# A change to a kernel

A Trainium2 kernel in Tile. Each change is traced through the code before it is run; then its result is given, and at the end why.

## The inputs

From the reference program:

~~~python
D_MODEL = 1024
BATCH = 1
SEQ = 256
DEPTH = 1
GRID_W = 64
N_MEM = 256
EPS = 1e-6
ATT_HEADS = 8
ATT_KV_HEADS = 2
ATT_HEAD_DIM = 64
ATT_WIDTH = ATT_HEADS * ATT_HEAD_DIM
KV_WIDTH = ATT_KV_HEADS * ATT_HEAD_DIM
ROPE_THETA = 10000.0
Q_BLOCK = 128
SGU_GROUPS = 4
SGU_WIDTH = 512
SGU_GROUP_CH = SGU_WIDTH // SGU_GROUPS
SGU_CHUNK = 128
IN_COLS = ATT_WIDTH + 2 * KV_WIDTH + 2 * SGU_WIDTH + 2 * D_MODEL
X_HEADS = 4
X_HEAD_DIM = 128
X_WIDTH = X_HEADS * X_HEAD_DIM
N_GROUPS = 4
EXPERTS_PER_GROUP = 4
N_EXPERTS = N_GROUPS * EXPERTS_PER_GROUP
TOP_K = 2
D_EXPERT = 512
DEPTH_2 = 2
N_MIXERS = 4
HEADS_PER_GROUP = 4
GROUP_WIDTH = D_MODEL // N_MIXERS
HD = GROUP_WIDTH // HEADS_PER_GROUP
MIX_WIDTH = N_MIXERS * GROUP_WIDTH
NSA_HEADS = HEADS_PER_GROUP
NSA_CMP_LEN = 32
NSA_CMP_STRIDE = 16
NSA_CMP_HIDDEN = 4 * HD
NSA_SEL_LEN = 64
NSA_TOPK = 16
NSA_WINDOW = 512
DIFF_HEADS = HEADS_PER_GROUP
DIFF_QK_DIM = HD // 2
DIFF_V_DIM = HD
GLA_HEADS = HEADS_PER_GROUP
HG_DK = HD
def setup_inputs(seed=0):
    out = dict(first_inputs(seed))
    for name, value in second_inputs(seed + 1).items():
        if name != "x":
            out[name + "_2"] = value
    return out
def setup_inputs(seed=0):
    import zlib
    import numpy as np
    out = dict(_drawn_inputs(seed))
    spreads = {}
    factors = {'nsa_qk_gain_2': 3.591,
     'diff_qk_gain_2': 3.562,
     'gla_norm_2': 2.947,
     'hgrn_norm_2': 3.634,
     'ple_norm_2': 19.249,
     'diff_lambda_2': 2.776,
     'diff_norm_2': 4.055}
    for name, (base, spread) in spreads.items():
        noise = np.random.default_rng([zlib.crc32(name.encode()), seed]).standard_normal(out[name].shape)
        drawn = base * np.exp(spread * noise) if base else spread * noise
        out[name] = __import__('jax').numpy.asarray(drawn.astype(out[name].dtype))
    for name, factor in factors.items():
        out[name] = (out[name] * factor).astype(out[name].dtype)
    return out
~~~

## The kernel

This version passes the check below. Parts that the changes do not touch are left out, as marked.

~~~python
import math
from contextlib import ExitStack, contextmanager
from functools import partial
from types import SimpleNamespace
import numpy as np
import concourse.bass as bass
import concourse.tile as tile
from concourse import mybir
from concourse._compat import with_exitstack
F32 = mybir.dt.float32
F32R = mybir.dt.float32r
BF16 = mybir.dt.bfloat16
# ... lines 13 to 30 left out
def _constants():
# ... lines 32 to 42 left out
    c["ahead"] = np.broadcast_to(np.where(np.arange(8) == 0, f(1000), f(0)), (128, 8))
# ... lines 44 to 87 left out
_ORDER2 = (
    "si di0 di1 gi nr sn ga dn s0 qk lq su l s1 s2 l64 c0 l32 dv l16 s3 d0 lv0 d1 d2 og0 c1 l8 l4 lv1 l2 og1 "
    "c2 l1 d3 l128 do c3 l0 m0 m1 lo m2 a0 e0 m3 a1 a2 b0 e1 b1 a3 e2 b2 e3 b3")
_TURN = (("u", 0), ("h", 1), ("v", 0), ("s", 2), ("d", 1))
MIX1 = dict(t8=3, t4=5, g8=2, e4=4, early=("rows", "qk", "sq", "w_sT", "v", "k_z", "g8", "e4", "tmp2"))
MIX2 = dict(t8=3, g3=3, g2=2, f4=2, qn=1, early=("at", "g3", "ld", "zg", "zh", "gqt", "gkt", "gb", "k2", "vsw", "nk_t", "nq_t", "hid", "cbl", "hv", "sm"))
_QPERM = np.concatenate([np.arange(h * 64, h * 64 + 64) for p in range(4) for h in (p, p + 4)])
def _layout(i):
# ... lines 96 to 118 left out
    gu = np.stack([i["w_gate"][0], i["w_up"][0]], 1).reshape(16, 2, 2, 4, 128, 512)
    a["w_gu1"] = gu.transpose(0, 1, 2, 4, 3, 5)
# ... lines 121 to 147 left out
    gu = np.stack([i["moe_w_gate_2"][0], i["moe_w_up_2"][0]], 1).reshape(8, 2, 2, 4, 128, 7, 512)
    a["w_gu2"] = gu.transpose(0, 5, 1, 2, 4, 3, 6)
# ... lines 150 to 162 left out
    def tile(self, shape, dt, name, tag=None, **k):
        return (self.first if (tag or name) in self.early else self.rest).tile(shape, dt, name=name, tag=tag or name, **k)
class _Prog:
    def __init__(self, ctx, tc, io, dump):
# ... lines 167 to 170 left out
        self.base = pool("raw", 4)
        self.raws = [self.base] * 4
        self.hls = self.hl = [pool("hl", 4)] * 4
        self.turn_of = self.turn_hl = 0
        self.ahead, self.once = [], []
        self.rs_ins = None
        self.sp = None
# ... lines 178 to 182 left out
        self.psD, self.psL = _Banks(pairs[0]), _Banks(pairs[1])
        self.psG = _Banks(ones[0], pairs[2], ones[1], pairs[2])
        self.psS, self.psO = _Banks(pairs[2], pairs[2], ones[0]), _Banks(ones[1])
        self.consts = self.cp.tile([128, _CW], F32, name="consts")
        self.ident = self.c("ident")
        self.x = self.cp.tile([128, 2, D], F32, name="xres")
# ... lines 189 to 194 stand in the diff
        nc.vector.memset(self.neghalf, -0.5)
        self.still = self.cp.tile([128, 128], BF16, name="still")
        nc.vector.memset(self.still, 0.0)
        self.mm_ins = None
        self.w_r = [self.cp.tile([128, 8, n], F32, name=f"w_r{n}") for n in (20, 8)]
        self.b_r = self.cp.tile([128, 20], F32, name="b_r")
        self.junk = self.cp.tile([128, D], BF16, name="junk")
    @contextmanager
    def phase(self, name, hl, raw=0, early=(), whole=False, **counts):
        self.counts = counts
        with ExitStack() as ctx:
            pool = lambda n, bufs: ctx.enter_context(self.tc.tile_pool(name=name + n, bufs=bufs))
            first, dead = self.raws, early and pool("_e", 2)
            if raw:
                self.raws = [pool("_r", raw)] * raw + first
            if whole:
                self.raws = self.raws + self.hls
            if hl:
                self.hl = self.hls + [pool("_w", hl)] * hl
            self.sp = _Tiles(early, dead, pool("", 2))
            self.turn_of = self.turn_hl = 0
            yield
            self.raws, self.hl = first, self.hls
        self.sp = None
# ... lines 219 to 224 left out
    def t8(self, name, dt=F32):
        return self.sp.tile([128, 2048], dt, name=name, tag="t8", bufs=self.counts["t8"])
# ... lines 227 to 229 left out
        return self.sp.tile(shape, dt, name=name, tag=tag, bufs=self.counts[tag])
    def bank(self, pool, name):
        return pool.take(name)
    def load(self, ap, cols=2048):
        if self.ahead:
            return self.ahead.pop(0)
        if self.turn_of == len(self.raws) and self.once:
            w = self.once.pop(0)
            self.nc.sync.dma_start(w[:, :cols], ap)
            return w
        w = self.raws[self.turn_of % len(self.raws)].tile([128, 2048], F32, name="raw")
# ... lines 241 to 254 left out
    def load_ahead(self, *aps):
        for ap in aps:
            w = self.base.tile([128, 2048], F32, name="raw")
            self.nc.sync.dma_start(w[:, :ap.shape[1]], ap)
            self.ahead.append(w)
    def split(self, src):
        nc = self.nc
        pool = self.hl[self.turn_hl % len(self.hl)]
        self.turn_hl += 1
        n = src.shape[1]
        wh = pool.tile([128, 1024], F32R, name="wh")[:, :n]
        wl = pool.tile([128, 1024], F32R, name="wl")[:, :n]
        hi = nc.scalar.copy(wh, src)
# ... lines 268 to 283 stand in the diff
                continue
            self.tc.add_manual_dep(i.ins, to.ins.name, mybir.DependencyInfo(
                mybir.DependencyClass.NoSync, mybir.DependencyReason.DATA), reason="issue order")
    def mm3(self, out, lhs, rhs, first, last):
        nc = self.nc
        nc.tensor.matmul(out, lhs[0], rhs[1], start=first, stop=False)
        nc.tensor.matmul(out, lhs[1], rhs[0], start=False, stop=False)
        self.mm_ins = nc.tensor.matmul(out, lhs[0], rhs[0], start=False, stop=last)
    def warm(self, n):
        ps = self.bank(self.psC, "ps_w")
        for _ in range(n):
            ins = self.nc.tensor.matmul(ps, self.still, self.still[:, None, :].to_broadcast([128, 4, 128]), start=True, stop=True)
            self.behind((ins,), (self.mm_ins,))
# ... lines 297 to 302 left out
    def rsqrt(self, dst, src, mul, add, n, pool=False):
# ... lines 304 to 317 left out
    def zero(self, t, to=0.0):
        self.behind((self.nc.gpsimd.memset(t, to),), (self.rs_ins,))
    def squares(self, c, n, ts=(0, 1)):
        w = D // n
        for t in ts:
            ins = self.nc.scalar.activation(self.junk[:, :w], self.x[:, t, c * w:(c + 1) * w], AF.Square,
                                            accum_out=self.ss[:, t, c:c + 1])
        self.ss_n = n
        return ins
# ... lines 327 to 330 left out
    def scale_by(self, x, rs):
        nc = self.nc
        xs = self.t8("xs").rearrange("p (t d) -> p t d", t=2)
# ... lines 334 to 338 left out
    def sum_x(self):
        if not self.ss_n:
            for c in range(4):
                self.squares(c, 4)
# ... lines 343 to 356 left out
    def split_evac(self, hi, lo, src, scale=None):
        nc = self.nc
        if scale is None:
            return nc.scalar.copy(hi, src), nc.vector.tensor_tensor(lo, src, hi.bitcast(F32), op=ALU.subtract)
        return (nc.scalar.activation(hi, src, AF.Identity, scale=scale),
                nc.vector.scalar_tensor_tensor(lo, src, scale, hi.bitcast(F32), op0=ALU.mult, op1=ALU.subtract))
    def transposed(self, xs, gain, pool=None, tag="t8"):
        nc = self.nc
        hi, lo = (self.tn(tag, "xt" + n, [128, 8, 256], F32R) for n in "hl")
        pool = pool or self.psA
        for k2 in range(4):
# ... lines 368 to 372 left out
            for k in range(2):
                kk = 2 * k2 + k
                ins = self.split_evac(hi[:, kk], lo[:, kk], ps[:, k], gain[:, kk:kk + 1])
        self.gates, self.tr_ins = [()] * 2 + [ins] * 8, ins
        return hi, lo
    def part_out(self, w, ps, xt, k0, n, g, first, last):
        nc = self.nc
        for t in range(2):
            for k in range(n):
                self.mm3(ps[:, t], [a[:, k0 + k, t * 128:(t + 1) * 128] for a in xt],
                         [a[:, k * 256:(k + 1) * 256] for a in w], first and k + t == 0, last and t == 1 and k + 1 == n)
        if last:
            xs = self.x[:, :, g * 256:(g + 1) * 256]
            nc.vector.tensor_tensor(xs, xs, ps, op=ALU.add)
            self.squares(g, 4)
    def turned(self, src, name, pool):
        ps = self.bank(pool, name).rearrange("p (c t) -> p c t", c=2)
# ... lines 390 to 393 left out
    def attend(self, sc):
# ... lines 395 to 404 left out
        ps = self.turned(lambda c, t: pr[:, t, c * 128:(c + 1) * 128], "ps_p", self.psS)
        p_t = self.sp.tile([128, 2, 256], F32, name="p_t", bufs=4)
        nc.scalar.copy(p_t, ps)
        return p_t
    def mixer1(self):
# ... lines 410 to 425 left out
        def mem_norm():
            mem = self.t8("mem").rearrange("p (t d) -> p t d", t=2)
# ... lines 428 to 432 left out
        def cross_k(g):
            if g == 0:
                v.ck_t = self.t4("ck_t", [128, 4, 256])
            nc.scalar.copy(v.ck_t[:, 2 * g:2 * g + 2], cols_of(v.mt, io["w_ckv"][g], "ps_ck"))
        def cross_v(g):
            if g == 0:
                v.cv = self.t4("cv", [128, 2, 512])
            nc.scalar.copy(v.cv[:, :, g * 256:(g + 1) * 256], rows_of(v.mt, io["w_ckv"][2 + g], "ps_cv"))
# ... lines 441 to 456 left out
        def qkv(g):
# ... lines 458 to 460 left out
            if g < 2:
                nc.scalar.copy(v.qk[:, :, g * 256:(g + 1) * 256], ps)
            else:
                nc.scalar.copy(v.qk[:, :, 512:640], ps[:, :, :128])
                nc.scalar.copy(v.v, ps[:, :, 128:])
# ... lines 466 to 489 left out
        def rotate():
            qk = v.qk
            ssq = self.sp.tile([128, 2, 10], F32, name="ssq")
            for t in range(2):
                sq = self.sp.tile([128, 10, 64], F32, name="sq", bufs=1)
                nc.scalar.activation(sq.rearrange("p h d -> p (h d)"), qk[:, t], AF.Square)
                nc.vector.tensor_reduce(ssq[:, t], sq, axis=AX.X, op=ALU.add)
# ... lines 497 to 500 left out
            for t in range(2):
                sq = self.sp.tile([128, 10, 64], F32, name="sq", bufs=1)
                for n, h0, h1 in (("q", 0, 8), ("k", 8, 10)):
                    ct, st = v.tab[n]
                    sh = [128, h1 - h0, 32]
                    for e in range(2):
                        nc.gpsimd.tensor_tensor(sq[:, h0:h1, e::2], qk4[:, t, h0:h1, 1 - e::2],
# ... lines 508 to 510 left out
                nc.vector.tensor_tensor(qk4[:, t], qk4[:, t], sq, op=ALU.add)
# ... lines 512 to 524 left out
        def head(h):
# ... lines 526 to 533 left out
            if h == 1:
                v.ot = [self.t4("o" + a, [128, 4, 256], F32R) for a in "hl"]
# ... lines 536 to 540 left out
            self.split_evac(v.ot[0][:, p], v.ot[1][:, p], o)
        def unit_mix(g2):
            if g2 == 0:
                v.st = [self.tn("e4", "s" + a, [128, 4, 256], F32R) for a in "hl"]
# ... lines 545 to 558 left out
            self.split_evac(v.st[0][:, sl], v.st[1][:, sl], tmp)
        def gate(g):
            if g == 0:
                v.gates = [self.tn("g8", "gates", [128, 2048]).rearrange("p (m a t) -> p m a t", m=4, a=2) for _ in range(2)]
            nc.scalar.activation(v.gates[g % 4 // 2][:, 2 * (g % 2):2 * (g % 2) + 2, g // 4], cols_of(v.xt, w_in[7 + g], "ps_g"),
                                 AF.Tanh, scale=0.5)
        def merge(mm):
            g, m = divmod(mm, 4)
            if mm == 0:
                v.mg = [self.t8("mg" + a, F32R).rearrange("p (k t) -> p k t", k=8) for a in "hl"]
# ... lines 569 to 574 left out
            nc.vector.scalar_tensor_tensor(tmp, v.gates[g][:, m], 1.0, ps, op0=ALU.add, op1=ALU.mult)
            nc.vector.tensor_tensor(tmp[:, 0], tmp[:, 0], tmp[:, 1], op=ALU.add)
            nc.scalar.activation(v.mg[0][:, mm], tmp[:, 0], AF.Copy, scale=0.5)
            nc.vector.scalar_tensor_tensor(v.mg[1][:, mm], tmp[:, 0], 0.5, v.mg[0][:, mm].bitcast(F32),
                                           op0=ALU.mult, op1=ALU.subtract)
        def out(g, i):
            if i == 0:
# ... lines 582 to 584 left out
                v.out.append((w, self.bank(self.psA, "ps_r").rearrange("p (t c) -> p t c", t=2)))
# ... lines 586 to 590 left out
        def cross_q(g):
            if g == 0:
                v.q_t = self.t4("q_t", [128, 4, 256])
                v.ot = [self.t4("o" + a, [128, 4, 256], F32R) for a in "hl"]
            nc.scalar.mul(v.q_t[:, 2 * g:2 * g + 2], cols_of(v.xt, io["w_cq"][g], "ps_cq"), 128 ** -0.5)
        def cross_head(h):
# ... lines 597 to 603 left out
            self.split_evac(v.ot[0][:, h], v.ot[1][:, h], o)
        def cross_out(i):
# ... lines 606 to 608 left out
            for g in range(2):
                w = self.split(v.wc[g][:, i * 1024:(i + 1) * 1024])
                for t in range(2):
# ... lines 612 to 614 left out
                    if i == 1:
                        xs = self.x[:, t, g * 512:(g + 1) * 512]
                        nc.vector.tensor_tensor(xs, xs, v.pc[g][t], op=ALU.add)
                        self.squares(g, 2, (t,))
# ... lines 619 to 643 left out
    def logits(self, gain, wr, n, xt):
# ... lines 645 to 647 left out
        for k2 in range(4):
            ps = self.turned(lambda c, t: self.x[:, t, (2 * k2 + c) * 128:(2 * k2 + c + 1) * 128], "ps_tr", self.psA)
            self.xt_ins = (
                nc.scalar.activation(xt[:, 2 * k2], ps[:, 0], AF.Identity, scale=gain[:, 2 * k2:2 * k2 + 1]),
                nc.vector.tensor_scalar(xt[:, 2 * k2 + 1], ps[:, 1], gain[:, 2 * k2 + 1:2 * k2 + 2], None, op0=ALU.mult))
# ... lines 653 to 658 left out
    def fill(self, n=1):
        for _ in range(n):
            if self.side:
                self.side.pop(0)()
# ... lines 663 to 695 left out
        ps = self.bank(self.psC, "ps_rk")[:, :2 * n].rearrange("p (t n) -> p t n", t=2)
        before = self.c("before").bitcast(BF16)
# ... lines 698 to 703 left out
    def split_rows(self, rs):
# ... lines 705 to 707 left out
        for t in range(2):
            for c in range(2):
                sl = slice(c * 512, (c + 1) * 512)
                hi = nc.scalar.activation(h[:, t, sl], self.x[:, t, sl], AF.Copy, scale=rs[:, t:t + 1])
                if t + c == 0:
                    self.behind((hi,), self.xt_ins)
        def low(t, c, last=None):
            sl = slice(c * 512, (c + 1) * 512)
            ins = nc.vector.scalar_tensor_tensor(l[:, t, sl], self.x[:, t, sl], rs[:, t:t + 1], h[:, t, sl].bitcast(F32),
                                                 op0=ALU.mult, op1=ALU.subtract)
            self.behind((ins,), (last,))
            return ins
        return (h, l), low, hi
    def gate_splits(self, rows, low, ev):
        self.last_ev = ev[7]
        self.gates = [(rows, low), (rows, ev[0][1]), (rows, ev[2][1]), (ev[1][0], ev[4][1]), (ev[4][0], ev[6][1]), ev[7]]
    def tokens_of(self, mask, n):
        ps = self.bank(self.psC, "ps_ct")[:, :n]
        for t in range(2):
            self.nc.tensor.matmul(ps, self.c("before").bitcast(BF16)[:, 128:], mask[:, t], start=t == 0, stop=t == 1)
# ... lines 728 to 735 left out
    def overflow(self, flag, parts, gain, comb, past, n, nf, gu, down):
        nc, tc = self.nc, self.tc
        over = self.small("over", 2, n)
        nc.vector.scalar_tensor_tensor(over, past[0], past[1], comb, op0=ALU.is_gt, op1=ALU.mult)
        some = nc.values_load(flag[0:1, 0:1])
        raws, self.raws, ahead, self.ahead = self.raws, [r for r in self.raws if r not in (self.base, self.hls[0])], self.ahead, []
        with tc.If(some > 0):
            idr = self.sp.tile([128, 128], F32R, name="idr", bufs=1)
            nc.vector.tensor_copy(idr, self.ident)
            xt = self.t8("xo").rearrange("p (k t) -> p k t", k=8)
            for k in range(8):
# ... lines 747 to 751 left out
                nc.scalar.activation(xt[:, k], ps, AF.Identity, scale=gain[:, k:k + 1])
# ... lines 753 to 755 left out
            with tc.For_i(0, n, 1) as e:
# ... lines 757 to 759 left out
                for f in range(nf):
                    acc = []
                    for a, pool in ((0, self.psB), (1, self.psC)):
                        self.turn_of = 0
                        w = [self.load(gu(e, f, a, c)).rearrange("p (k c) -> p k c", k=4) for c in range(2)]
# ... lines 765 to 769 left out
                        acc.append(pss)
                    ht = self.t8("hto")[:, :1024].rearrange("p (k t) -> p k t", k=4)
                    for m in range(2):
                        sl = slice(2 * m, 2 * m + 2)
                        nc.scalar.activation(ht[:, sl], acc[0][m], AF.Silu)
                        nc.vector.tensor_tensor(ht[:, sl], ht[:, sl], acc[1][m], op=ALU.mult)
                    for c in range(2):
                        w = self.load(down(e, f, c))
                        for q, k, h, r in self.down_parts(w, nf, c):
                            for t in range(2):
                                nc.tensor.matmul(y[2 * t + h], ht[:, k, t * 128:(t + 1) * 128], r,
                                                 start=f == 0 and k == 0, stop=f == nf - 1 and k == 3)
                for t in range(2):
                    for c in range(2):
                        xo = self.x[:, t, c * 512:(c + 1) * 512]
                        nc.vector.scalar_tensor_tensor(xo, y[2 * t + c], oc[:, t:t + 1], xo, op0=ALU.mult, op1=ALU.add)
            for c in range(2):
                self.squares(c, 2)
        self.raws, self.ahead = raws, ahead
# ... lines 789 to 792 left out
    def moe1(self):
        nc, io = self.nc, self.io
        gain = self.gcols[:, 3]
        rs = self.rstd_x()
        self.once = [self.t8("x_t")]
        ps = self.logits(gain, self.w_r[0], 20, self.once[0])
# ... lines 799 to 810 left out
        for t in range(2):
            ins = nc.vector.scalar_tensor_tensor(groups(mask)[:, t], r[:, t, 1:], 1.5, selb[:, t], op0=ALU.is_lt, op1=ALU.mult)
        low(1, 0, ins)
# ... lines 814 to 821 left out
        comb = self.small("comb", 2, 16)
        nc.vector.tensor_tensor(groups(comb), w4[:, :, None, :].to_broadcast(sh), groups(mask), op=ALU.mult)
        self.dump("comb", comb)
        y = [self.bank(self.psA, "ps_y") for _ in range(4)]
        st = {}
        def places(g):
# ... lines 828 to 832 left out
            st["xe", g] = self.t8("xe").rearrange("p (k e s) -> p k e s", k=8, e=4)
        def gather(g, k):
            oh, xe = st["oh", g], st["xe", g]
# ... lines 836 to 838 left out
            if k % 2:
                nc.vector.tensor_scalar(xe[:, k], ps, gain[:, k:k + 1], None, op0=ALU.mult)
            else:
                nc.scalar.activation(xe[:, k], ps, AF.Identity, scale=gain[:, k:k + 1])
        def turn(j):
# ... lines 844 to 847 left out
            for t in range(2):
                nc.tensor.matmul(ps[:, 256:258], oh[:, t], comb[:, t, 2 * j:2 * j + 2], start=t == 0, stop=t == 1)
# ... lines 850 to 856 left out
        def products(ps, xs, aps, first=True, last=True):
# ... lines 858 to 862 left out
        def up(j, a):
            xe = st["xe", j // 2]
# ... lines 865 to 874 left out
        def hidden(j):
# ... lines 876 to 878 left out
            ht = self.sp.tile([128, 4, 128], F32, name="ht")
            nc.scalar.copy(ht.rearrange("p f s -> p (f s)"), pt)
            st["ht", j] = ht
        def down(j):
            ht = st["ht", j]
# ... lines 884 to 957 left out
    def head_rstd(self, name, x, d, pool=True):
# ... lines 959 to 961 left out
        for t in range(2):
            sq = self.sp.tile([128, 512], F32, name="hsq", tag="pr", bufs=3)
# ... lines 964 to 968 left out
    def mixer2(self, l):
# ... lines 970 to 1053 left out
        def diff(h):
# ... lines 1055 to 1061 left out
            nc.scalar.copy(v.od[:, h // 2], self.pair_out((v.pd, pt), (vs, vs)))
        def narrow():
            w = self.weights(io[f"w_sm_{l}"], 8)
            ps = self.bank(self.psD, "ps_sm").rearrange("p (m t) -> p m t", m=2)
# ... lines 1066 to 1069 left out
            for j in range(2):
                nc.vector.tensor_copy(v.k2[:64, j], ps[64 * j:64 * j + 64, 0])
                nc.scalar.copy(v.k2[64:, j, :255], ps[64 * j:64 * j + 64, 0, 1:])
            v.sm = self.sp.tile([28, 256], F32, name="sm", bufs=1)
            nc.vector.tensor_copy(v.sm, ps[:28, 1])
        def gate_in():
            v.zz = self.tn("g3", "zz", [128, 2, 384])
            nc.scalar.copy(v.zz[:, :, :256], rows_of(0, "ps_rf"))
        def gates():
# ... lines 1079 to 1086 left out
            nc.scalar.activation(v.ng, ps2[:, :64].rearrange("p (t c) -> p t c", t=2)[:, :, 16:28], AF.Tanh, scale=0.5)
# ... lines 1088 to 1091 left out
            nc.scalar.activation(kh, zz[:, :, :256], AF.Tanh, scale=0.5)
            v.lg = lg = self.tn("g3", "lg", [128, 2, 384])
            ab = self.tn("g3", "ab", [128, 2, 384])
            lo = 256 * l
            nc.scalar.activation(ab[:, :, lo:], zz[:, :, lo:], AF.Abs)
            nc.scalar.activation(ab[:, :, lo:], ab[:, :, lo:], AF.Exp, scale=-1.0)
# ... lines 1098 to 1120 left out
            nc.scalar.activation(ab[:, :, lo:], ab[:, :, lo:], AF.Ln, bias=1.0)
            nc.vector.scalar_tensor_tensor(lg[:, :, lo:], zz[:, :, lo:], 0.0, ab[:, :, lo:], op0=ALU.min, op1=ALU.subtract)
            nc.vector.tensor_scalar(lg[:, :, 256:], lg[:, :, 256:], 1.0 / 16, None, op0=ALU.mult)
            self.dump(f"lg{l}", lg)
        def linear_qk():
# ... lines 1126 to 1128 left out
            nc.scalar.copy(v.kt[:, 2], ps[:, 1])
        def linear_q():
            nc.scalar.copy(v.qt[:, :2], cols_of(2, "ps_rq"))
        def sums():
# ... lines 1133 to 1137 left out
            nc.scalar.copy(v.kt[:, :2], ps)
            for c0, c1 in ((0, 2), (2, 3)):
# ... lines 1140 to 1144 left out
                nc.scalar.copy(b[:, c0:c1], ps[:, :c1 - c0])
            v.level = self.linear_attention(v.qt, v.kt, b)
        def linear_v(g):
            if g == 0:
                v.vv = self.tn("f4", "vv", [128, 2, 512])
            nc.scalar.copy(v.vv[:, :, g * 256:(g + 1) * 256], rows_of(8 + g, "ps_vv"))
# ... lines 1151 to 1154 left out
        def out_gate(g):
# ... lines 1156 to 1161 left out
            nc.scalar.activation(og, ps, AF.Tanh, scale=0.5)
# ... lines 1163 to 1179 left out
        def to_mix(c2):
            if not hasattr(v, "mix"):
                v.mix = [self.t8("mix", F32R).rearrange("p (k t) -> p k t", k=8) for _ in range(2)]
            if c2 == 0:
                ps = o_s
            elif c2 == 1:
# ... lines 1186 to 1189 left out
            self.split_evac(v.mix[0][:, sl], v.mix[1][:, sl], ps)
        def out(g, m):
            if g not in v.out:
                w = self.load(io[f"w_out2_{l}"][g].rearrange("p k c -> p (k c)"))
                bank = self.bank((self.psD, self.psD, self.psO, self.psL)[g], "ps_r").rearrange("p (t c) -> p t c", t=2)
# ... lines 1195 to 1200 left out
        steps = dict(si=sparse_in, sn=sparse_norm, dn=diff_norm, dv=diff_v, nr=narrow, gi=gate_in, ga=gates, qk=linear_qk,
                     lq=linear_q, su=sums, do=diff_out, lo=linear_out)
# ... lines 1203 to 1215 left out
    def linear_attention(self, qt, kt, b):
# ... lines 1217 to 1219 left out
        for _ in range(2):
# ... lines 1221 to 1226 left out
            zs.append((zg, zh))
            xk.append(x)
# ... lines 1229 to 1256 left out
        def level(lv, vv=None, out=None):
# ... lines 1258 to 1265 left out
            if lv == 0:
                for c in range(2):
# ... lines 1268 to 1273 left out
                    nc.scalar.copy(out[:, 2 * c:2 * c + 2], ps)
# ... lines 1275 to 1287 left out
            nc.scalar.activation(blk(d)[:, :, :lv], blk(d)[:, :, :lv], AF.Exp, scale=-1.0)
            nc.vector.tensor_tensor(blk(x)[:, :, :lv], blk(kt)[:, :, :lv], blk(d)[:, :, :lv], op=ALU.mult)
            fill_z(z, d, lv)
            if lv == 128:
                ps = self.bank(self.psL, "ps_lg").rearrange("p (h t) -> p h t", h=4)
                nc.tensor.matmul(ps, x[:, 2, :128], z[0].rearrange("p h i t -> p h (i t)"), start=True, stop=True)
                nc.scalar.copy(at[:, :4, 1], ps)
# ... lines 1295 to 1298 left out
                nc.scalar.copy(at[:, 4:, 1], ps)
# ... lines 1300 to 1303 left out
            for i in range(2):
                ps = scores(x, z, i).rearrange("p h (n s) -> p h n s", s=lv)
                if lv >= 32:
                    for n in range(64 // lv):
                        r = slice(2 * n * lv, 2 * n * lv + lv)
                        nc.scalar.copy(at[r, :, 2 * i, (2 * n + 1) * lv:(2 * n + 2) * lv], ps[r, :, n])
# ... lines 1310 to 1313 left out
    def compressed(self, l, k2, pos, cw2, gc, q_t, ng, out):
        nc, io = self.nc, self.io
        ps = self.bank(self.psD, "ps_ch").rearrange("p (j c) -> p j c", j=2)
# ... lines 1317 to 1329 left out
        nc.scalar.copy(hid, ps)
# ... lines 1331 to 1333 left out
        ps = self.bank(self.psD, "ps_cht")[:, :128].rearrange("p (j c n) -> p j c n", j=2, c=2)
# ... lines 1335 to 1339 left out
        nc.scalar.activation(th, ps[:, :, :, :15], AF.Tanh, scale=0.5)
# ... lines 1341 to 1345 left out
        ps = self.bank(self.psD, "ps_cc")
# ... lines 1347 to 1352 left out
        for h in range(4):
            nc.scalar.copy(vc[32 * h:32 * h + 32, h], ps[32 * h:32 * h + 32, 64:128])
# ... lines 1355 to 1363 left out
        ps = self.bank(self.psD, "ps_kct")
        nc.tensor.transpose(ps[:, :15], kc.rearrange("p a d -> p (a d)"), self.ident[:15, :15])
        for a in range(2):
            r = slice(64 * a, 64 * a + 64)
            nc.scalar.activation(kct[r, a, :15], ps[r, :15], AF.Identity, scale=gc[r, 3:4])
# ... lines 1369 to 1371 left out
        ps = self.bank(self.psD, "ps_cs")[:, :128].rearrange("p (t h n) -> p t h n", t=2, h=4)
# ... lines 1373 to 1390 left out
        ps = self.bank(self.psD, "ps_pc")
# ... lines 1392 to 1394 left out
        nc.scalar.copy(pct, ps[:, :256])
        ps = self.bank(self.psD, "ps_co").rearrange("p (c t) -> p c t", c=2)
        for c in range(2):
            nc.tensor.matmul(ps[:, c], vc[:, 2 * c:2 * c + 2].rearrange("p h d -> p (h d)"), pct, start=True, stop=True)
        nc.vector.tensor_tensor(out, out, ps, op=ALU.add)
# ... lines 1400 to 1408 left out
    def sparse_head(self, q_t, k_t, ng, h):
# ... lines 1410 to 1416 left out
        for t in range(2):
# ... lines 1418 to 1425 left out
            prs.append(pr)
# ... lines 1427 to 1432 left out
        for br in range(2):
# ... lines 1434 to 1436 left out
            nc.scalar.copy(pts[:, br], ps[:, :3])
        return pts
    def diff_head(self, l, q_t, k_t, lam):
# ... lines 1440 to 1445 left out
        self.behind((nc.vector.tensor_tensor(lm, l4[:, :, 0], l4[:, :, 1], op=ALU.mult),), self.tr_ins[1:])
# ... lines 1447 to 1450 left out
        def head(h):
# ... lines 1452 to 1454 left out
            for c in range(2):
# ... lines 1456 to 1469 left out
                prs.append(pr)
# ... lines 1471 to 1473 left out
            for c in range(2):
# ... lines 1475 to 1480 left out
                nc.scalar.copy(pts[:, c], ps[:, :3])
            return pts
        return head
    def ple_rows(self, l):
# ... lines 1485 to 1489 left out
        for t in range(2):
            for c in range(2):
# ... lines 1492 to 1495 left out
                nc.scalar.copy(pp[:, t, c * 512:(c + 1) * 512], ps)
        return pp
    def ple(self, l, pp=None):
# ... lines 1499 to 1504 left out
        for g in range(4):
# ... lines 1506 to 1511 left out
            nc.scalar.activation(th, ps, AF.Tanh, scale=0.5)
            nc.vector.scalar_tensor_tensor(th, th, 1.0, pp[:, :, sl], op0=ALU.add, op1=ALU.mult)
            nc.vector.scalar_tensor_tensor(self.x[:, :, sl], th, 0.5, self.x[:, :, sl], op0=ALU.mult, op1=ALU.add)
            if l == 0:
                self.squares(g, 4)
# ... lines 1517 to 1519 left out
    def ffn(self):
# ... lines 1521 to 1525 left out
        for j in range(14):
# ... lines 1527 to 1529 left out
            hl = self.sp.tile([128, 2, 256], F32R, name="ffl")
            for m in range(2):
# ... lines 1532 to 1535 left out
                nc.scalar.activation(sg, ps[:, 0], AF.Silu)
                nc.vector.tensor_tensor(sg, sg, ps[:, 1], op=ALU.mult)
                nc.scalar.copy(hh[:, m], sg)
                nc.vector.tensor_tensor(hl[:, m], sg, hh[:, m].bitcast(F32), op=ALU.subtract)
            wd = self.weights(io["w_fd"][j], 2)
            for k in range(2):
                for t in range(2):
                    for c in range(2):
                        self.mm3(y[2 * t + c], [a[:, k, t * 128:(t + 1) * 128] for a in (hh, hl)],
                                 wd(k, c * 512, (c + 1) * 512), j + k == 0, j == 13 and k == 1)
        for t in range(2):
            for c in range(2):
                xs = self.x[:, t, c * 512:(c + 1) * 512]
                nc.vector.tensor_tensor(xs, xs, y[2 * t + c], op=ALU.add)
                self.squares(c, 2, (t,))
        self.dump("h0b", self.x)
        return pp
    def moe2(self):
        nc, io = self.nc, self.io
        gain = self.gcols[:, 8]
        rs = self.rstd_x()
        self.once = [self.t8("once"), self.t8("x_t")]
        ps = self.logits(gain, self.w_r[1], 8, self.once[1])
# ... lines 1559 to 1563 left out
        ins = nc.vector.tensor_scalar(mask, self.before(lg), 1.5, None, op0=ALU.is_lt)
        low(1, 0, ins)
        rk = self.ranks(mask, 8)
        comb = self.top2(lg, 8, mask)
        st = {}
        def order():
            cnt = self.tokens_of(mask, 8)
            place, c8 = self.c("place"), self.small("cnt8", 8)
            nc.vector.tensor_tensor(c8, cnt, self.c("ahead"), op=ALU.add)
# ... lines 1573 to 1581 left out
            for n, a in (("rk_o", rk), ("comb_o", comb)):
# ... lines 1583 to 1594 left out
        def load_order():
            _, e = nc.values_load_multi_w_load_instructions(st["idx"][0:1, :], engines=(mybir.EngineType.SP,), min_val=0, max_val=7)
# ... lines 1597 to 1602 left out
        def places(g):
# ... lines 1604 to 1606 left out
            ins = nc.vector.tensor_tensor(oh, self.c("slots")[:, None, None, :w].to_broadcast([128, 2, n, w]),
                                          r[:, :, p:p + n, None].to_broadcast([128, 2, n, w]), op=ALU.is_equal)
            if g != "f":
                self.behind((ins,), self.last_ev[1:])
            st["oh", g] = oh
            if g == "p":
                st["xe", 6] = self.sp.tile([128, 8, 128], F32, name="xp", bufs=1)
                return ins
            for i in range(n):
                st["oh", p + i] = oh[:, :, i]
                xe = self.t8("xe", F32R)
                st["xe", p + i] = [xe[:, h * 1024:(h + 1) * 1024].rearrange("p (k s) -> p k s", k=8) for h in range(2)]
            return ins
        def gather(g, k):
            p, n, w = groups[g]
            oh = st["oh", g].rearrange("p t e s -> p t (e s)")
            ps = self.bank(self.psG if g == "f" else self.psC, "ps_ga")[:, :n * w]
            for i, (t, h) in enumerate((t, h) for t in range(2) for h in range(2)):
# ... lines 1625 to 1636 stand in the diff
                nc.tensor.transpose(ps[:, t * 128:(t + 1) * 128], st["oh", p][:, t].bitcast(F32), self.ident)
            oht = self.sp.tile([128, 256], F32R, name="oht", bufs=1)
            nc.scalar.copy(oht, ps[:, :256])
            st["oht", p] = oht
        def turn_narrow():
            oh = st["oh", "p"].rearrange("p t e s -> p t (e s)").bitcast(F32)
# ... lines 1643 to 1645 left out
            for t in range(2):
                nc.tensor.matmul(ps[:, 256:258], oh[:, t], st["comb_o"][:, t, 6:8], start=t == 0, stop=t == 1)
            oht = self.sp.tile([128, 256], F32R, name="ohtn", bufs=1)
            cw = self.small("cw", 1)
            nc.scalar.copy(oht, ps[:, :256])
            for b in range(2):
                r = slice(64 * b, 64 * b + 64)
                nc.scalar.copy(cw[r], ps[r, 256 + b:257 + b])
            st["oht", 6] = oht, cw
        def products(out, xs, kt, aps, first, last):
            ws = [self.load(ap.rearrange("p k c -> p (k c)")) for ap in aps]
            n = 4 // kt
            for k in range(kt):
                for i in range(n):
                    for b in range(2):
                        sl = slice(64 * b, 64 * b + 64)
                        ins = nc.tensor.matmul(out[i][sl], xs(k, sl), ws[b][:, (n * k + i) * 512:(n * k + i + 1) * 512],
                                               start=first and k == 0, stop=last and k == kt - 1)
                        self.behind((ins,), (self.mm_ins,))
                        self.mm_ins = ins
        def narrow(f, part):
            both = range(2)
            if part < 2:
                ps = self.bank(self.psD, "ps_gn")
                for c in both:
                    products([ps], lambda k, sl: st["xe", 6][:, 4 * c + k, sl], 4,
# ... lines 1672 to 1681 stand in the diff
            for c in both:
                products(st["yd", 6], lambda k, sl: st["htn"][:, 2 * c + k, sl], 2,
                         [of("w_d2", 6 + b, f, c) for b in both], f + c == 0, f == 6 and c == 1)
            if f == 6:
# ... lines 1686 to 1693 stand in the diff
                ins = nc.tensor.transpose(ps[:, k * 128:(k + 1) * 128], h[:, k * 128:(k + 1) * 128], self.ident)
                self.behind((ins,), (self.mm_ins,))
            return ps
# ... lines 1697 to 1723 stand in the diff
            if f == 0:
                st["yd", p] = [self.bank(self.psB, "ps_yd") for _ in range(2)]
            yd, ht = st["yd", p], st["ht", n]
            for c in range(2):
                w = self.weights(of("w_d2", p, f, c), 2)
                for k in range(2):
# ... lines 1730 to 1742 stand in the diff
            ps = self.bank(self.psC, "ps_sc")
            oht = st["oht", p][0] if p == 6 else st["oht", p]
            for i in range(2):
                ins = nc.tensor.matmul(ps, oht[:, t * 128:(t + 1) * 128], st["o", p][c][i], start=i == 0, stop=i == 1)
# ... lines 1747 to 1759 stand in the diff
        at = {(0, 3): "a", (2, 3): "b", (4, 3): "c"}
        for n in range(43):
            if n == 1:
                load_order()
                places("p")
                self.side += [partial(gather, "p", k) for k in range(8)]
            if n < 42:
                p, f = divmod(n, 7)
                if f == 2:
                    self.side.append(partial(turn, p))
                if n == 5:
                    self.side.append(turn_narrow)
                if (p, f) in at:
                    self.fill(99)
                    g = at[p, f]
                    places(g)
# ... lines 1776 to 1788 stand in the diff
                      lambda e, f, a, c: io["w_gu2"][bass.ds(e, 1), f, a, c].rearrange("o p k c -> (o p) (k c)"),
                      lambda e, f, c: io["w_d2"][bass.ds(e, 1), f, c].rearrange("o p k c -> (o p) (k c)"))
        self.dump("h1b", self.x)
@with_exitstack
def tile_two_blocks(ctx, tc, io, out, dump=None, start=None):
    p = _Prog(ctx, tc, io, dump)
    p.out = out
    def block1():
        with p.phase("mix1", 1, **MIX1):
            p.mixer1()
        with p.phase("moe1", 0, raw=6, whole=True, t8=3):
            p.moe1()
    def layer0():
        with p.phase("mix2_0", 0, **MIX2):
            p.first_norm = not start
            p.mixer2(0)
        with p.phase("ffn", 4, t8=3):
            p.ple(0, p.ffn())
# ... lines 1807 to 1813 stand in the diff
    if start and start != "block1":
        p.load_consts()
        p.load_x()
    for f in (block1, layer0, layer1):
        if not start or f.__name__ == start:
            f()
    if start and start != "layer1":
# ... lines 1821 to 1835 left out
~~~

## The check

Each version is built for the chip and then run in the instruction-level simulator with its race detector on. The run must end, and the outputs must be finite and agree with the reference within bounds. A version can fail by a data race, a semaphore race, a deadlock, NaN or inf, wrong values, a read of memory that it has not written, or a refusal by the build. The simulator fills memory that was never written with NaN and refuses most reads of bytes that still belong to an earlier tile. Tile gives a tile its slot at its first write; tiles of one tag take their slots in the order in which the code first writes them, while other ready work may be reordered; a deadlock over slots is found when the kernel is built.

## Change 1, to the kernel above

~~~diff
--- before.py
+++ after.py
@@ -189,6 +189,7 @@
         self.ss = self.cp.tile([128, 2, 4], F32, name="ss_x")
         self.ss_n, self.gates = 0, []
         self.side = []
+        self.late, self.last_split = [], None
         self.first_norm = False
         self.gcols = self.cp.tile([128, 10, 8], F32, name="gcols")
         self.neghalf = self.cp.tile([128, 32], F32, name="neghalf")
@@ -268,16 +269,28 @@
         lo = nc.vector.tensor_tensor(wl, src, wh.bitcast(F32), op=ALU.subtract)
         if self.gates:
             self.behind((hi, lo), self.gates.pop(0))
+        self.last_split = hi, lo
         return wh, wl
     def weights(self, ap, kt):
         cols = ap.shape[2]
         w = self.load(ap.rearrange("p k c -> p (k c)"), kt * cols)
         n = kt // 2 * cols
         tiles = [self.split(w[:, i * n:(i + 1) * n]) for i in range(2)]
+        self.run_late()
         def at(k, c0=0, c1=cols):
             o = k % (kt // 2) * cols
             return [t[:, o + c0:o + c1] for t in tiles[k // (kt // 2)]]
         return at
+    def later(self, chunks, do):
+        self.late.append([chunks, do])
+    def run_late(self, whole=False):
+        due, self.late = self.late, []
+        for n, do in due:
+            if whole or n <= 1:
+                for ins in do():
+                    self.behind((ins,), (self.last_split[0 if ins.ins.engine == mybir.EngineType.Activation else 1],))
+            else:
+                self.late.append([n - 1, do])
     def behind(self, ins, last):
         for i, to in zip(ins, last):
             if not to:
@@ -1625,12 +1638,17 @@
                 ins = nc.tensor.matmul(ps, parts[h][:, t, k * 128:(k + 1) * 128], oh[:, t], start=i == 0, stop=i == 3)
                 if g != "f":
                     self.behind((ins,), (self.mm_ins,))
-            if g == "p":
-                return nc.scalar.activation(st["xe", 6][:, k], ps, AF.Identity, scale=gain[:, k:k + 1])
-            for i in range(n):
-                xe = st["xe", p + i]
-                ins = self.split_evac(xe[0][:, k], xe[1][:, k], ps[:, i * 128:(i + 1) * 128], gain[:, k:k + 1])
-            return ins
+            def empty():
+                if g == "p":
+                    return nc.scalar.activation(st["xe", 6][:, k], ps, AF.Identity, scale=gain[:, k:k + 1]),
+                ins = ()
+                for i in range(n):
+                    xe = st["xe", p + i]
+                    ins += self.split_evac(xe[0][:, k], xe[1][:, k], ps[:, i * 128:(i + 1) * 128], gain[:, k:k + 1])
+                return ins
+            if g == "f":
+                return empty()
+            self.later(1, empty)
         def turn(p):
             ps = self.bank(self.psC, "ps_oh")
             for t in range(2):
@@ -1672,10 +1690,11 @@
                              [of("w_gu2", 6 + b, f, part, c) for b in both], c == 0, c == 1)
                 if part == 0:
                     st["hn"] = self.sp.tile([128, 512], F32, name="hn", bufs=1)
-                    nc.scalar.activation(st["hn"], ps, AF.Silu)
+                    self.later(ahead, lambda: (nc.scalar.activation(st["hn"], ps, AF.Silu),))
                     return
-                nc.vector.tensor_tensor(st["hn"], st["hn"], ps, op=ALU.mult)
-                self.side.insert(0, turn_hn)
+                hn = st["hn"]
+                self.later(ahead, lambda: (nc.vector.tensor_tensor(hn, hn, ps, op=ALU.mult),))
+                turns.append(turn_hn)
                 return
             if f == 0:
                 st["yd", 6] = [self.bank(self.psL, "ps_yn") for _ in both]
@@ -1686,8 +1705,8 @@
                 finish(6, st["yd", 6], st["oht", 6][1])
         def turn_hn():
             ps = turned(st["hn"])
-            st["htn"] = self.sp.tile([128, 4, 128], F32, name="htn", tag="hn", bufs=1)
-            nc.scalar.copy(st["htn"].rearrange("p k s -> p (k s)"), ps)
+            htn = st["htn"] = self.sp.tile([128, 4, 128], F32, name="htn", tag="hn", bufs=1)
+            self.later(ahead - 1, lambda: (nc.scalar.copy(htn.rearrange("p k s -> p (k s)"), ps),))
         def turned(h):
             ps = self.bank(self.psC, "ps_ht")
             for k in range(4):
@@ -1697,27 +1716,31 @@
         def up(n):
             p, f = divmod(n, 7)
             xe = st["xe", p]
-            gu = []
+            h = self.sp.tile([128, 512], F32, name="he", bufs=1)
             for a in range(2):
-                ps = self.bank(self.psD, "ps_gu")
                 for c in range(2):
                     w = self.weights(of("w_gu2", p, f, a, c), 4)
+                    if c == 0:
+                        ps = self.bank(self.psD, "ps_gu")
                     for k in range(4):
                         self.mm3(ps, [x[:, 4 * c + k] for x in xe], w(k), c + k == 0, c == 1 and k == 3)
                     if 2 * a + c == 1:
                         turn_h(n - 1)
-                    self.fill()
-                gu.append(ps)
-            h = self.sp.tile([128, 512], F32, name="he", bufs=1)
-            nc.scalar.activation(h, gu[0], AF.Silu)
-            nc.vector.tensor_tensor(h, h, gu[1], op=ALU.mult)
+                    elif 2 * a + c == 3 and turns:
+                        turns.pop(0)()
+                    else:
+                        self.fill()
+                if a == 0:
+                    self.later(ahead - 1, lambda ps=ps: (nc.scalar.activation(h, ps, AF.Silu),))
+                else:
+                    self.later(ahead - 1, lambda ps=ps: (nc.vector.tensor_tensor(h, h, ps, op=ALU.mult),))
             st["h", n] = h
         def turn_h(n):
             if n < 0:
                 return
             ps = turned(st["h", n])
             ht = [self.sp.tile([128, 4, 128], F32R, name="ht" + i) for i in "hl"]
-            self.split_evac(*(t.rearrange("p k s -> p (k s)") for t in ht), ps)
+            self.later(ahead - 1, lambda: self.split_evac(*(t.rearrange("p k s -> p (k s)") for t in ht), ps))
             st["ht", n] = ht
         def down(n):
             p, f = divmod(n, 7)
@@ -1730,13 +1753,15 @@
                     for i in range(2):
                         self.mm3(yd[i], [x[:, 2 * c + k] for x in ht], w(k, i * 512, (i + 1) * 512),
                                  f + c + k == 0, f == 6 and c + k == 2)
+                if c == 0:
+                    self.fill()
             if f == 6:
                 finish(p, yd)
         def finish(p, yd, scale=None):
             st["o", p] = []
             for c in range(2):
                 o = [self.sp.tile([128, 512], F32R, name="oe" + i, tag="oe", bufs=3) for i in "hl"]
-                self.split_evac(o[0], o[1], yd[c], scale)
+                self.later(1 + c, lambda o=o, y=yd[c]: self.split_evac(o[0], o[1], y, scale))
                 st["o", p].append(o)
             self.side += [partial(scatter, p, c, t) for c in range(2) for t in range(2)]
         def scatter(p, c, t):
@@ -1747,13 +1772,16 @@
                 self.behind((ins,), (self.mm_ins,))
                 self.mm_ins = ins
             xo = self.x[:, t, c * 512:(c + 1) * 512]
-            if p == 6:
-                add = nc.vector.tensor_tensor(xo, xo, ps, op=ALU.add)
+            def empty():
+                if p == 6:
+                    return nc.vector.tensor_tensor(xo, xo, ps, op=ALU.add),
+                w = comb[:, t, 0:1] if p == 0 else st["comb_o"][:, t, p:p + 1]
+                return nc.vector.scalar_tensor_tensor(xo, ps, w, xo, op0=ALU.mult, op1=ALU.add),
+            if p == 5:
+                st["last"] = *empty(), self.squares(c, 2, (t,))
             else:
-                w = comb[:, t, 0:1] if p == 0 else st["comb_o"][:, t, p:p + 1]
-                add = nc.vector.scalar_tensor_tensor(xo, ps, w, xo, op0=ALU.mult, op1=ALU.add)
-            if p == 5:
-                st["last"] = self.squares(c, 2, (t,)), add
+                self.later(1, empty)
+        turns, ahead = [], len(self.hl) // 2
         thirds = {round(2 + 1.85 * i): divmod(i, 3) for i in range(21)}
         self.gate_splits(rows, low(1, 1, places("f")), [gather("f", k) for k in range(8)])
         order()
@@ -1776,13 +1804,20 @@
                     self.side += [partial(gather, g, k) for k in range(8)]
                 up(n)
             else:
+                self.run_late(True)
                 turn_h(n - 1)
+                self.run_late(True)
             if n > 0:
                 down(n - 1)
             if n in thirds:
+                if thirds[n] == (0, 0):
+                    self.fill(99)
+                    self.run_late(True)
                 narrow(*thirds[n])
+        self.run_late(True)
         self.fill(99)
-        self.gates = [(), st["last"], st["last"]]
+        add, sq = st["last"]
+        self.gates = [(), (sq, add), (sq, add)]
         flat = lambda a: a.rearrange("p k c -> p (k c)")
         self.load_ahead(flat(io["p_t_1"]), flat(io["w_pp_1"]), flat(io["w_ple_1"][0]), flat(io["w_ple_1"][1]))
         self.overflow(st["flag"], parts, gain, comb, (st["past"], 64 - 1000.5), 8, 7,
@@ -1807,7 +1842,7 @@
     def layer1():
         with p.phase("mix2_1", 0, **MIX2):
             p.mixer2(1)
-        with p.phase("moe2", 0, raw=6, t8=4):
+        with p.phase("moe2", 2, raw=4, t8=4):
             p.moe2()
         with p.phase("ple1", 2, t8=3):
             p.ple(1)
~~~

### Trace

1. Hunks in order.
 - `__init__`: adds `self.late`, `self.last_split`.
 - `split`/`weights`: records (hi, lo); calls `run_late()` after each chunk's two splits, before its matmuls.
 - `later`/`run_late`/`behind`: a queue of counted closures, each placed behind the last split on its engine.
 - `gather`: evacuation of `psC` into `xe` deferred by 1, except group "f".
 - `narrow`: Silu and multiply of `psD` into `hn` deferred by `ahead`; `turn_hn` goes to `turns`.
 - `turn_hn`, `turn_h`: `psC` copy deferred by `ahead - 1`.
 - `up`: `psD` bank taken after the weights; `h` created first; Silu and multiply deferred by `ahead - 1`.
 - `down`: one fill after c == 0. `finish`: `oe` splits deferred by 1 + c. `scatter`: add deferred by 1, except p == 5.
 - Main loop: whole flushes and reordered `gates`. Phase: `hl` 0 to 2, `raw` 6 to 4.

2. Space. A raw tile is 2048 fp32 = 8 KiB; two fewer save 16 KiB. The new `_w` pool holds `wh` and `wl`, 4 KiB each, two bufs: 16 KiB. The balance is zero.

3. Counting. `self.hl = self.hls + [pool("_w", hl)] * hl` gives 4 + 2 = 6, so `ahead` is 3. A closure with n <= 1 runs at the next `weights`, so `later(1)`, `later(2)`, `later(3)` run at the first, second and third following calls. Could the late placement make a cycle? Six half-chunk slots mean that the split of chunk i+3 needs only the matmuls of chunk i. A copy registered after chunk i with count 2 sits behind the split of i+2, which needs the matmuls of i-1. Count 3 sits behind the split of i+3, which needs chunk i, already traced. Each of these waits points backwards.

4. `psD`, two banks X and Y if `pairs[0]` is a pair (its definition is left out).
 - n = 0: X taken after w0, its Silu registered after chunk 1 and run at w3; Y taken after w2, its multiply registered after chunk 3. No `down` follows, so it runs at w1 of n = 1. n = 1 takes X after w0 and Y after w2, both read by then.
 - n = 2: Y is read at the second chunk of `down(1)`. `narrow(0, 0)` then takes X with count 3. n = 3 takes Y after w0; the narrow Silu runs inside w2; only then does `if c == 0: ps = self.bank(self.psD, "ps_gu")` take X. What closes this is that X is first written again after the weights, and so after that Silu.

5. `h`, one buf "he". `h(0)` gets its Silu at w3 of n = 0, its multiply at w1 of n = 1; `turn_h(0)` follows the matmuls of that same chunk. `h(1)` is first written at w3 of n = 1. Creating `h` early takes no slot. The first lambda binds `ps=ps`; `h` is local to the call, so no closure sees a later tile.

6. `psC`: does a third take come before a pending read? The user set needs two banks. In a middle trip, chunk 1 takes one for `turn_h` (count 2), chunk 2's fill a second (count 1); w3 reads both. Chunk 3 takes one by `turn_hn` (count 2) or a fill (count 1, read at the first `weights` of `down`); the fill in `down` takes the second; the second `weights` of `down` reads what is still pending. Chunk 0's fill is read at w1. At most two are pending. The count of `psC` banks is in left-out lines; `overflow` uses `psB` and `psC` two banks each beside four in `psA`, which fits eight.

7. `fill(99)` runs without weights between items. At n = 2 the side held 8 gathers from n = 1; trips 1 and 2 consume 4 each, leaving only `turn(0)`, which evacuates at once. The next calls, at n = 3, 17, 31, find nothing left from the printed appends: scatters queued at n = 14 and 28 drain in the following trip, `turn` items in the trip that appends them. The last call comes after `run_late(True)` and holds p == 5 scatters, whose `empty()` runs immediately. No long pile of deferred readers forms.

8. Are reads behind their writers?
 - The eighth "p" gather is emptied in `down(1)` at n = 2; `narrow(0, 0)` follows a flush besides.
 - Group "a" starts at n = 3, eight gathers end in n = 4, `up(7)` reads later. "b" (17 to 18, read from 21) and "c" (31 to 32, read at 35) also fit.
 - `turn_h(n - 1)` is copied at w3, then `down(n - 1)` reads `ht`. At n = 42 the flush after `turn_h` supplies it.
 - `thirds` is 2, 4, 6, 8, 9, 11, ..., 32, 33, 35, 37, 39. Tightest: part 1 at n = 32, part 2 at n = 33. The multiply runs at w2 of 33, `turn_hn` after chunk 3, its copy in `down(32)`'s second weights, then part 2 reads `htn`. For 8 and 9, the Silu at w2 of 9 precedes part 1's end-of-trip multiply registration. `hn` and `htn`, one slot, alternate in that order.

9. `oe`: four tiles, `bufs=3`. Could o[1]'s low half deadlock? It is traced at w1 of the next trip and waits for o[0]'s high half, released after `scatter(p, 0, 1)` following chunk 2. That needs chunk 2's low split on VectorE, traced later than the blocked subtract. The added edge puts the subtract behind split w1 only; nothing puts w2's split behind the subtract, and ready work may pass it. Reads also fit: o[0] exists at w0 before chunk 0's scatter, o[1] at w1. For p = 6, finished at n = 39, n = 40 gives four fills likewise, as `turns` is empty by then. `yd` banks are read by w1, before the next `down` with f == 0.

10. `once`: `load` pops these when `turn_of` equals `len(self.raws)`, now 8, so loads 9 and 10 fall in `down(0)` at n = 1. `x_t` was used in `logits`, complete in trace order. In `overflow` the filtered list has 4 entries; `once` is already empty, so its length test pops nothing.

11. Legality. Deferred operations are the same ScalarE and VectorE reads of PSUM; the Trainium skill's PSUM page allows these engines to read it and bars GpSimd and DMA, neither of which is added. `st["last"]` is (add, sq), swapped back to (sq, add) as `gates` pairs with (hi, lo). `gather("f")` still returns a hi/lo pair when its group holds one expert, as `turn(p)` and the "a" start at p = 1 suggest; `groups` is left out. `last_split` is set before any closure runs.

12. Weighing. No fault was found. The riskiest access is the narrow product's `psD` bank held to the third next chunk, closed by its Silu running in `self.weights` before the bank's next first write; next is the `oe` wait, closed by one-way issue edges. The remaining doubt is the unseen bank makeup and slot scheduling. The forecast is that the version passes.

Verdict before the run: it passes the check (chance of passing: 82 in 100).

### Result

The version passed the check. It also gave the right result on a Trainium2 chip.

## Why change 1 passed

A near version read memory that it had not written, or went out of bounds:

~~~text
RuntimeError: Attempt to read data for sbuf tensor xp_11205 (id: 1329) accessed memory that's potentially conflicting with
  - dq_t_9348 (line 164, id: 1117)
~~~

From that version to this one:

~~~diff
--- before.py
+++ after.py
@@ -1754,4 +1754,6 @@
                         self.mm3(yd[i], [x[:, 2 * c + k] for x in ht], w(k, i * 512, (i + 1) * 512),
                                  f + c + k == 0, f == 6 and c + k == 2)
+                if c == 0:
+                    self.fill()
             if f == 6:
                 finish(p, yd)
@@ -1809,4 +1811,7 @@
                 down(n - 1)
             if n in thirds:
+                if thirds[n] == (0, 0):
+                    self.fill(99)
+                    self.run_late(True)
                 narrow(*thirds[n])
         self.run_late(True)
~~~

The tightest place is `narrow(0, 0)` at n = 2, which reads all eight slices of `xp` through `st["xe", 6][:, 4 * c + k, sl]`. Each slice needs a gather taken from `self.side`, and then its deferred evacuation.

The eight "p" gathers enter at n = 1. `up` pops three per trip: chunk 1 goes to `turn_h`, and `turns` is still empty. The fill in `down` adds one. Trips 1 and 2 therefore give 4 + 4 = 8. The eighth gather, issued after c == 0 of `down(1)`, is emptied by the `weights` call for c == 1. `fill(99)` and `run_late(True)` then also guarantee an empty queue.

The near version lacks exactly these lines. It gets 3 + 3 = 6 gathers, so k = 6 and 7 are not yet written when `products` reads them (c = 1, k = 2 and 3). Those bytes still belong to an older tile, which is what "xp_11205 ... potentially conflicting with - dq_t_9348" says. The message names the tiles but not the slices; the slices come from the count.

The deciding rule is the check's stated refusal to read bytes of an earlier tile, together with the trip count in the code. By that count either added hunk alone gets all eight slices written before the read; neither was run alone, and the flush alone would also have `turn(0)` take a `psC` bank while two gathers are still unread.

The trace in hindsight. Steps 7 and 8 decided it: "trips 1 and 2 consume 4 each" and the eighth gather "emptied in `down(1)`", both right when recounted as three fills in `up` plus one in `down`. Step 12 ranked the `psD` hold and the `oe` wait highest and left out the `xp` fill count, where the near version broke. Steps 4, 6 and 11 rested on left-out lines (bank makeup, `groups`), and step 10 on the unseen increment of `turn_of`. The pass settles that no slot deadlock arises for `oe` and that the unseen bank counts suffice.

To carry over. When filler work feeding a later read is popped from a queue at fixed points and its write is deferred, count pops and deferral per trip up to the first reader, or look for a flush before it.
